# A change to a kernel

A Trainium2 kernel in Tile. Each change is traced through the code before it is run; then its result is given, and at the end why.

## The inputs

From the reference program:

~~~python
D_MODEL = 1024
BATCH = 1
SEQ = 256
DEPTH = 2
N_A = DEPTH // 2
N_B = DEPTH - N_A
HEAD_DIM = 64
MEM_LEN = 256
N_MEM_HEADS = 4
MEM_WIDTH = N_MEM_HEADS * HEAD_DIM
MIX_WIDTH = D_MODEL - MEM_WIDTH
CONV_CH = MIX_WIDTH
CONV_WIDTH = 31
N_FOX_HEADS = MIX_WIDTH // HEAD_DIM
D_FF = 2816
FFN_CONV_WIDTH = 3
BLOCK_Q = 128
RMS_EPS = 1e-6
LN_EPS = 1e-5
N_A_2 = DEPTH // 2
N_B_2 = DEPTH - N_A_2
PLE_DIM = 256
EPS = 1e-6
NEG = -1e30
BIG = 1e30
RET_HEADS = D_MODEL // 256
RET_QK_DIM = D_MODEL // RET_HEADS
RET_V_DIM = 2 * RET_QK_DIM
RET_QK_W = RET_HEADS * RET_QK_DIM
RET_V_W = RET_HEADS * RET_V_DIM
RET_CHUNK = 128
ROPE_BASE = 10000.0
NSA_DK = 128
NSA_DV = 128
NSA_W = 2 * D_MODEL
NSA_HEADS = NSA_W // NSA_DV
NSA_GROUPS = 4
NSA_HPG = NSA_HEADS // NSA_GROUPS
NSA_KV_W = NSA_GROUPS * NSA_DK
CMP_LEN = 32
CMP_STRIDE = 16
CMP_HIDDEN = 256
SEL_BLOCK = 64
N_SEL = 16
WIN = 512
Q_BLOCK = 128
_drawn_inputs = setup_inputs
def setup_inputs(seed=0):
    out = dict(first_inputs(seed))
    for name, value in second_inputs(seed + 1).items():
        if name != "x":
            out[name + "_2"] = value
    return out
def setup_inputs(seed=0):
    import zlib
    import numpy as np
    out = dict(_drawn_inputs(seed))
    spreads = {}
    factors = {'b_glu': 3.452,
     'ln_b': 3.761,
     'g_mem': 8.0,
     'ret_norm_2': 3.12,
     'ret_gn_2': 6.287,
     'kv_norm_2': 8.0,
     'cmp_pe_k_2': 8.0,
     'cmp_pe_v_2': 60.202,
     'nsa_norm_2': 8.0,
     'ple_norm_2': 42.734,
     'final_norm_2': 7.985}
    for name, (base, spread) in spreads.items():
        noise = np.random.default_rng([zlib.crc32(name.encode()), seed]).standard_normal(out[name].shape)
        drawn = base * np.exp(spread * noise) if base else spread * noise
        out[name] = __import__('jax').numpy.asarray(drawn.astype(out[name].dtype))
    for name, factor in factors.items():
        out[name] = (out[name] * factor).astype(out[name].dtype)
    return out
~~~

## The kernel

This version passes the check below. Parts that the changes do not touch are left out, as marked.

~~~python
from contextlib import ExitStack
import numpy as np
import concourse.bass as bass
import concourse.tile as tile
from concourse import mybir
from concourse._compat import with_exitstack
F32 = mybir.dt.float32
F32R = mybir.dt.float32r
AF = mybir.ActivationFunctionType
OP = mybir.AluOpType
AX = mybir.AxisListType
P = 128
T = 256
D = 1024
KD = D // P
NFF = 2816 // P
UNIT = 1024
NEG = -1e30
WBUFS = 6
LOOK = 4 * UNIT + 768
NSLOTS = 45
LATE = 7
NDEF = 5
ORDER = ["g0", "g1", "c0", "q", "g2", "c1", "M", "k0", "g3", "c2", "a", "g4", "c3", "g5", "c4", "c5", "e0", "k1", "L"]
NATIVE = ("a", "ag", "qm0_", "dg", "mk", "mv", "em0_")
GROUP = 4
GAPS = {"pg1_0": 512, "qm1_0": 512, "rg0_0": 512, "dn1_0": 512, "wo1_0": 512, "up1_0": 512}
XNORM = 2
LNACT = ((0, 1),)
YB = 4
ONEMEAN = ("ffn0", "ffn1")
RTB = 2
CMP = ["kc", "ks", "kw", "w1k", "vc", "vs", "w1v", "vw"]
EMB = 1
FEED1 = 1
TOKPOS = 2
NSCALE = 0
LOS = [("wo0_g", 1, 0), ("up0_0", 0, 0), ("up0_4", 4, 0), ("dn0_0", 5, 2), ("qm1_0", 5, 1),
       ("vb0", 4, 0), ("kb0", 3, 2), ("wo1_0", 2, 0), ("up1_0", 3, 1), ("dn1_0", 7, 5),
       ("rq0_0", 7, 1), ("ro0", 8, 4), ("pg0_0", 6, 2), ("kc0", 3, 0), ("w1k", 0, 0),
       ("vc0", 4, 2), ("ng0", 2, 1), ("pg1_0", 5, 2), ("em1_0", 5, 1)]
NLOAD = 1
XDVE = (1, 3, 5, 7)
PART = {"wo1_": (6, 7), "ro": (6, 12), "no": (2, 12)}
NPE = (5, 5, 5, 5, 5, 5)
NACT = (8, 9, 9, 9, 9, 8)
def _fm(w, order=None):
    k, n = w.shape
    a = w.reshape(k // P, P, n // P, P)
    if order is not None:
        a = a[order]
    return [a[:, :, c, :].transpose(1, 0, 2).reshape(P, k) for c in range(n // P)]
def _tm(w):
    k, n = w.shape
    return w.reshape(k // P, P, n).transpose(1, 0, 2).reshape(P, -1)
class Layout:
    def __init__(self):
        self.off, self.width = {}, {}
        self.gap, self.native = {}, set()
        self.n = 0
        self.parts = []
    def add(self, name, width, arr=None):
        self.off[name], self.width[name] = self.n, width
        self.n += width
        if arr is not None:
            assert arr.shape == (P, width), (name, arr.shape, width)
            self.parts.append(arr)
def weight_stream(I):
    L = Layout()
    def add(name, arr):
        gap = -L.n % UNIT if name == "wo0_g" else GAPS.get(name, 0)
        if gap:
            L.add(f"gap {name}", gap, np.zeros((P, gap), np.float32))
        L.gap[name] = gap
        if name.rstrip("0123456789") in NATIVE or name[:2] in ("mk", "mv"):
            L.native.update(range(L.n // UNIT, (L.n + arr.shape[1] - 1) // UNIT + 1))
        L.add(name, arr.shape[1], arr)
    wa = _fm(I["w_in_a"][0])
    kv = []
    for l in range(2):
        wm = I["w_mem_kv"][l]
        kv.append(_fm(wm[:, :256]) + [_tm(wm[:, 256:])])
    def glu(c):
        add(f"a{c}", wa[c])
        add(f"ag{c}", wa[6 + c])
    def conv(c):
        w = I["w_dw_a"][0]
        d = np.zeros((P, NPE[c], P), np.float32)
        if not NPE[c]:
            return
        for j in range(NPE[c]):
            d[np.arange(P), j, np.arange(P)] = w[j, P * c:P * c + P]
        add(f"dg{c}", d.reshape(P, -1))
    def mem_kv(l):
        for nm, a in zip((f"mk{l}_0", f"mk{l}_1", f"mv{l}"), kv[l]):
            add(nm, a)
    for op in ORDER:
        if op[0] == "e":
            for c, a in enumerate(_fm(I["ple_w_emb_2"][int(op[1])])):
                add(f"em{op[1]}_{c}", a)
        elif op[0] == "g":
            glu(int(op[1]))
        elif op[0] == "c":
            conv(int(op[1]))
        elif op[0] == "k":
            mem_kv(int(op[1]))
        elif op == "q":
            add("qm0_0", wa[12])
            add("qm0_1", wa[13])
    mem_first = [6, 7, 0, 1, 2, 3, 4, 5]
    def out(nm, w, order=None):
        n, kp = PART[nm]
        ch = _fm(w, order)
        for c in range(n):
            add(f"{nm}{c}", ch[c][:, :P * kp])
        for c in range(n):
            add(f"{nm}{c}b", ch[c][:, P * kp:])
        for c in range(n, KD):
            add(f"{nm}{c}", ch[c])
    ch = _fm(I["w_out"][0], mem_first)
    g = np.stack([c.reshape(P, KD, P) for c in ch[:GROUP]], axis=2)
    add("wo0_g", g.reshape(P, -1))
    for c in range(GROUP, KD):
        add(f"wo0_{c}", ch[c])
    ffn_stream(add, I, 0)
    wk = I["w_kvf"]
    wb = _fm(I["w_in_b"][0])
    for c in range(2):
        add(f"qm1_{c}", wb[6 + c])
    add("vb0", _tm(np.ascontiguousarray(wk[:, 768:1280])))
    add("vb1", _tm(np.ascontiguousarray(wk[:, 1280:1536])))
    kk = _fm(np.ascontiguousarray(wk[:, :768]))
    for c in range(6):
        add(f"kb{c}", kk[c])
# ... lines 135 to 137 left out
    r = I["ret_w_in_2"][0]
    rq, rk, rv, rg = _fm(r[:, :1024]), _fm(r[:, 1024:2048]), r[:, 2048:4096], _fm(r[:, 4096:])
    for h in range(4):
        for c in range(2):
# ... lines 142 to 151 left out
    for nm in CMP:
        if nm in ("kc", "ks", "kw", "vc"):
            for c, a in enumerate(_fm(six[("kc", "vc", "ks", "", "kw").index(nm)])):
                add(f"{nm}{c}", a)
        elif nm in ("vs", "vw"):
            add(nm, _tm(six[3 if nm == "vs" else 5]))
        else:
            add(nm, _tm(I["cmp_w1_k_2" if nm == "w1k" else "cmp_w1_v_2"]))
    wn = I["nsa_w_in_2"][0]
    nq, ng = _fm(wn[:, :2048]), _fm(wn[:, 2048:4096])
    for h in range(4):
        add(f"nq{h}", nq[h])
    for p in range(8):
        for h in (2 * p, 2 * p + 1):
            add(f"ng{h}", ng[h])
        if p < 6:
            for h in (2 * p + 4, 2 * p + 5):
                add(f"nq{h}", nq[h])
    out("no", I["nsa_w_out_2"][0])
    ple_stream(add, I, 1)
    pad = -L.n % UNIT
    if pad:
        add("pad", np.zeros((P, pad), np.float32))
    return L
def ffn_stream(add, I, l):
    up, dn = _fm(I["w_up"][l]), _fm(I["w_down"][l])
    for c in range(NFF):
        add(f"up{l}_{c}", up[c])
        add(f"uv{l}_{c}", up[NFF + c])
    for c in range(KD):
        add(f"dn{l}_{c}", dn[c])
def ple_stream(add, I, l):
    em, ga = _fm(I["ple_w_emb_2"][l]), _fm(I["ple_w_gate_2"][l])
    for c in range(KD):
        if f"e{l}" not in ORDER:
            add(f"em{l}_{c}", em[c])
        add(f"pg{l}_{c}", ga[c])
def params(I):
    L = Layout()
    def cols(name, v):
        v = np.asarray(v).reshape(-1)
        n = -(-v.size // P)
        a = np.zeros((n * P,), np.float32)
        a[:v.size] = v
        L.add(name, n, a.reshape(n, P).T)
    cols("g_mix0", I["g_mix"][0])
    cols("b_glu", I["b_glu"][0])
    L.add("ident", P, np.eye(P, dtype=np.float32))
    L.add("early", 0)
    cols("g_mem", I["g_mem"])
    cols("b_dw_a", I["b_dw_a"][0])
    w = I["w_dw_a"][0].reshape(31, 6, P)
    L.add("w_dw_a", 186, w.transpose(2, 1, 0).reshape(P, 186))
    L.add("mid", 0)
    cols("g_mix1", I["g_mix"][1])
    for l in range(2):
        cols(f"g_ffn{l}", I["g_ffn"][l])
    for nm in ("g_kv", "g_final", "kv_norm_2", "final_norm_2"):
        cols(nm, I[nm])
    cols("ret_norm", I["ret_norm_2"][0])
    cols("nsa_norm", I["nsa_norm_2"][0])
    for l in range(2):
        cols(f"ple_norm{l}", I["ple_norm_2"][l])
    cols("ln_g", I["ln_g"][0])
    cols("ln_b", I["ln_b"][0])
    for l in range(2):
        w = I["w_dw_f"][l].reshape(3, 2 * NFF, P)
        L.add(f"w_dw_f{l}", 6 * NFF, w.transpose(2, 1, 0).reshape(P, 6 * NFF))
        cols(f"b_dw_f{l}", I["b_dw_f"][l])
    bf = np.zeros(P, np.float32)
    bf[0:6], bf[32:38] = I["b_f"][0::2], I["b_f"][1::2]
    cols("b_f", bf)
    cols("ret_gn", I["ret_gn_2"][0])
    L.add("pe_k", 32, I["cmp_pe_k_2"].T)
    L.add("pe_v", 32, I["cmp_pe_v_2"].T)
    return L
def constants():
    L = Layout()
# ... lines 230 to 250 left out
def rope_decay():
    half = 128
    f32 = np.float32
    inv = np.power(f32(10000.0), -np.arange(half, dtype=f32) / f32(half)).astype(f32)
    ang = (np.arange(T, dtype=f32)[:, None] * inv[None, :]).astype(f32).astype(np.float64)
    cs = np.concatenate([np.cos(ang).T, np.sin(ang).T], axis=1).astype(np.float32)
# ... lines 257 to 259 left out
    for h in range(4):
        d = np.where(n >= m, np.exp(np.maximum(n - m, 0) * lg[h]) / 16.0, 0.0)
        dd.append(d.reshape(2, P, T).transpose(1, 0, 2).reshape(P, 2 * T))
    return cs, np.concatenate(dd, axis=1).astype(np.float32)
def small_weights(I):
    L = Layout()
    wf = np.zeros((D, 38), np.float32)
    wf[:, 0:6], wf[:, 32:38] = I["w_kvf"][:, 1536::2], I["w_kvf"][:, 1537::2]
    L.add("f", 304, _tm(wf))
    L.add("bg", 384, _tm(np.ascontiguousarray(I["nsa_w_in_2"][0][:, 4096:])))
    L.add("w2k", 256, _tm(I["cmp_w2_k_2"]))
    L.add("w2v", 256, _tm(I["cmp_w2_v_2"]))
    return L
def _chunks_t(a):
    t, d = a.shape
    return np.ascontiguousarray(a.T.reshape(d // P, P, t).transpose(1, 0, 2).reshape(P, -1))
class Slots:
    def __init__(self, pool, n):
        self.free, self.n = [], 0
        self.add(pool, n)
        self.low = n
    def add(self, pool, n):
        self.free += [pool.tile([P, 512], F32R, name=f"slot{i}") for i in range(self.n, self.n + n)]
        self.n += n
    def get(self):
        t = self.free.pop(0)
        self.low = min(self.low, len(self.free))
        return t
    def put(self, *ts):
        self.free.extend(ts)
class Split:
    def __init__(self, slot):
        self.slot = slot
        self.hi = slot[:, 0:256]
        self.lo = slot[:, 256:512]
@with_exitstack
def block_kernel(ctx, tc, A, out, WL, PL, CL, SL, stop=None, dbg=None):
    nc = tc.nc
    pe, act, dve, pool = nc.tensor, nc.scalar, nc.vector, nc.gpsimd
    const = ctx.enter_context(tc.tile_pool(name="const", bufs=1))
    wraw = ctx.enter_context(tc.tile_pool(name="wraw", bufs=4))
    wspl = ctx.enter_context(tc.tile_pool(name="wspl", bufs=WBUFS))
    fp = ctx.enter_context(tc.tile_pool(name="fp", bufs=2))
    tiny = ctx.enter_context(tc.tile_pool(name="tiny", bufs=4))
    dram = ctx.enter_context(tc.tile_pool(name="dram", bufs=1, space=bass.MemoryType.DRAM))
    psum = ctx.enter_context(tc.tile_pool(name="psum", bufs=1, space=bass.MemoryType.PSUM))
    slots = Slots(const, NSLOTS - LATE)
    cnt = [0]
    def name(p="t"):
        cnt[0] += 1
        return f"{p}{cnt[0]}"
    NBANK = {"acc": 3, "s": 2, "pt": 2, "o": 1}
    WIDE = ("acc", "acc", "acc", "s", "s", "pt", "pt")
    wide = [True, 0, ("acc", "acc", "pt", "acc", "pt")]
    def bank(tag=None):
        if tag is None:
            tag = "acc"
            if wide[0]:
                tag = wide[2][wide[1] % len(wide[2])]
                wide[1] += 1
        return psum.tile([P, 512], F32, tag=tag, name=name(tag), bufs=NBANK[tag])
    def f1(tag="f", w=256, bufs=8):
        return fp.tile([P, w], F32, tag=tag, name=name(tag), bufs=bufs)
# ... lines 323 to 326 left out
    def phase(nm):
        phases.close()
        if nm == "ffn0":
            slots.add(late.enter_context(tc.tile_pool(name="late", bufs=1)), LATE)
        cur[0] = phases.enter_context(tc.tile_pool(name=nm, bufs=1))
    def g1(tag, w=256, bufs=1):
        return cur[0].tile([P, w], F32, tag=tag, name=name(tag), bufs=bufs)
    def tn(w=2, rows=P):
        return tiny.tile([rows, w], F32, tag=f"tn{w}", name=name("tn"))
    def f32(ap):
        return ap.bitcast(F32)
    one = const.tile([P, 1], F32, name="one")
    pool.memset(one, 1.0)
    act.activation(one, one, AF.Tanh)
    par = const.tile([P, PL.n], F32, name="par")
    early = PL.off["early"]
    nc.sync.dma_start(par[:, 0:early], A["par"][:, 0:early])
    xall = const.tile([P, KD * T], F32, name="xall")
    x = [xall[:, T * k:T * k + T] for k in range(KD)]
    def pcol(nm, c=0):
        o = PL.off[nm] + c
        return par[:, o:o + 1]
    ws = A["ws"]
    NU = ws.shape[0]
    raw, whi, wlo = {}, {}, {}
    state = {"dma": 0, "split": 0, "next": 0}
    lo_from = [(WL.off[nm] // UNIT, n, ph) for nm, n, ph in LOS]
    def lo_on_pool(i):
        u, n, ph = [a for a in lo_from if a[0] <= i][-1]
        return n and (i - u) % n == ph
    def load(n):
        while state["dma"] < min(n, NU):
            i = state["dma"]
            if i in WL.native:
                raw[i] = wspl.tile([P, UNIT], F32, tag=("whi", "wlo")[i % 2], name=f"wf{i}")
            else:
                raw[i] = wraw.tile([P, UNIT], F32, tag="raw", name=f"raw{i}")
            nc.sync.dma_start(raw[i], ws[i])
            state["dma"] += 1
    def advance(off):
        u = off // UNIT
        ahead = (off + LOOK) // UNIT
        load(ahead + 4 if ahead else 1)
        while state["split"] < NU and state["split"] <= ahead:
            i = state["split"]
            if i in WL.native:
                state["split"] += 1
                continue
            whi[i] = wspl.tile([P, UNIT], F32R, tag="whi", name=f"whi{i}")
            wlo[i] = wspl.tile([P, UNIT], F32R, tag="wlo", name=f"wlo{i}")
            act.copy(whi[i], raw[i])
            on_pool = lo_on_pool(i)
            eng = pool if on_pool else dve
            eng.tensor_tensor(wlo[i], raw[i], f32(whi[i]), op=OP.subtract)
            state["split"] += 1
        for d in (raw, whi, wlo):
            for i in [i for i in d if i < u]:
                del d[i]
    def wblk(nm, o, n):
        off = WL.off[nm] + o
        assert off == state["next"] + (WL.gap[nm] if o == 0 else 0), nm
        state["next"] = off + n
        advance(off)
        u, c = divmod(off, UNIT)
        if u in WL.native:
            return raw[u][:, c:c + n], None
        return whi[u][:, c:c + n], wlo[u][:, c:c + n]
    tok = [xall[:, D * tt:D * tt + D] for tt in range(2)]
    for i in range(3):
        if i == TOKPOS:
            load(1)
        if i < 2:
            nc.sync.dma_start(tok[i], A["xtok"][i])
    load(NLOAD)
    mid = PL.off["mid"]
    nc.sync.dma_start(par[:, early:mid], A["par"][:, early:mid])
    advance(-LOOK)
    cst = const.tile([P, CL.n], F32, name="cst")
    def ccol(nm, n):
        o = CL.off[nm]
        return cst[:, o:o + n]
    ident = par[:, PL.off["ident"]:PL.off["ident"] + P]
    ones = const.tile([P, P], F32, name="ones")
    pool.memset(ones, 1.0)
    mhalf = const.tile([P, 2], F32, name="mhalf")
    pool.memset(mhalf, -0.5)
    def mm3(ps, ahi, alo, bhi, blo, start, stop):
        pe.matmul(ps, lhsT=ahi, rhs=bhi, start=start, stop=False)
        pe.matmul(ps, lhsT=ahi, rhs=blo, start=False, stop=False)
        pe.matmul(ps, lhsT=alo, rhs=bhi, start=False, stop=stop)
    def pv(ps, terms, start=True, stop=True):
        n = len(terms)
        for i, (ah, al, bh, bl) in enumerate(terms):
            pe.matmul(ps, lhsT=ah, rhs=bh, start=start and i == 0, stop=False)
            pe.matmul(ps, lhsT=al, rhs=bh, start=False, stop=False)
        for i, (ah, al, bh, bl) in enumerate(terms):
            pe.matmul(ps, lhsT=ah, rhs=bl, start=False, stop=stop and i == n - 1)
    def proj(ps, nm, X, start=True, stop=True):
        for k, s in enumerate(X):
            hi, lo = wblk(nm, P * k, P)
            if lo is None:
                pe.matmul(ps, lhsT=hi, rhs=s, start=start and k == 0, stop=stop and k == len(X) - 1)
                continue
            mm3(ps, hi, lo, s.hi, s.lo, start and k == 0, stop and k == len(X) - 1)
    def proj_tm(pss, nm, X, n):
        for k in range(len(X)):
            hi, lo = wblk(nm, n * k, n)
            for tt in range(2):
                c = slice(P * tt, P * tt + P)
                if lo is None:
                    pe.matmul(pss[tt], lhsT=X[k][:, c], rhs=hi, start=k == 0, stop=k == len(X) - 1)
                    continue
                pe.matmul(pss[tt], lhsT=X[k].hi[:, c], rhs=hi, start=k == 0, stop=False)
                pe.matmul(pss[tt], lhsT=X[k].hi[:, c], rhs=lo, start=False, stop=False)
                pe.matmul(pss[tt], lhsT=X[k].lo[:, c], rhs=hi, start=False, stop=k == len(X) - 1)
    def split(src, hi, lo):
        act.copy(hi, src)
        dve.tensor_tensor(lo, src, f32(hi), op=OP.subtract)
    def new_split(src):
        s = Split(slots.get())
        split(src, s.hi, s.lo)
        return s
    def scaled_split(src, col, eng=act):
        s = Split(slots.get())
        if eng is act:
            act.activation(s.hi, src, AF.Copy, scale=col)
        else:
            eng.tensor_scalar(s.hi, src, col, None, op0=OP.mult)
        dve.scalar_tensor_tensor(s.lo, src, col, f32(s.hi), op0=OP.mult, op1=OP.subtract)
        return s
    def free(*ss):
        for s in ss:
            slots.put(s.slot)
    class Rms:
        def __init__(self, name):
            self.name, self.acc, self.last = name, None, None
        def feed(self, src, col=None):
            if self.last is not None:
                pool.tensor_tensor(self.acc, self.acc, self.last, op=OP.add)
            first = self.acc is None
            q = f1("sqa", bufs=2) if first else f1("sq", bufs=3)
            if col is None:
                act.activation(q, src, AF.Square)
            else:
                act.activation(q, src, AF.Square, scale=col)
            if first:
                self.acc = q
            else:
                self.last = q
        def mean(self):
            if self.name in ONEMEAN and self.last is not None:
                pool.tensor_tensor(self.acc, self.acc, self.last, op=OP.add)
                self.last = None
            ps = bank("o")
            for tt in range(2):
                c = slice(P * tt, P * tt + P)
                one = self.last is None
                pe.matmul(ps[:, tt:tt + 1], lhsT=self.acc[:, c], rhs=ones[:, 0:1], start=True, stop=one)
                if not one:
                    pe.matmul(ps[:, tt:tt + 1], lhsT=self.last[:, c], rhs=ones[:, 0:1], start=False, stop=True)
            return ps[:, 0:2]
        def col(self, eps=1e-6):
            v = tn()
            dve.tensor_scalar(v, self.mean(), 1.0 / D, eps, op0=OP.mult, op1=OP.add)
            return rsqrt(v)
    def rsqrt(v, w=2):
        r = tn(w)
        pool.tensor_tensor(r, v, mhalf[:, 0:w], op=OP.pow)
        return r
    def spread(cols, keep=None, both=False):
        dg = f1("dg", 256, bufs=1)
        for tt in range(2):
            dve.tensor_scalar(dg[:, P * tt:P * tt + P], ident, cols[:, tt:tt + 1], None, op0=OP.mult)
        ps = bank("o")
        pe.matmul(ps[:, 0:256], lhsT=ones, rhs=dg, start=True, stop=True)
        rb = f1("rb", bufs=3) if keep is None else g1(keep)
        act.copy(rb, ps[:, 0:256])
        return (rb, ps[:, 0:256]) if both else rb
    def transpose(o, i):
        pe.transpose(o, i, ident)
    def residual(ps, k):
        dve.tensor_tensor(x[k], ps, x[k], op=OP.add)
    done = []
    def dump(nm, ap):
        if dbg is not None and nm in dbg:
            nc.sync.dma_start(dbg[nm], ap)
    SC64 = 0.125
    phase("conv")
    def token_stats(t, junk, ss, tt):
        c = ss[:, tt:tt + 1]
        act.activation(junk, t, AF.Square, accum_out=c)
        dve.tensor_scalar(c, c, 1.0 / D, 1e-6, op0=OP.mult, op1=OP.add)
        pool.tensor_tensor(c, c, mhalf[:, 0:1], op=OP.pow)
        return c
    r0 = tn()
    junk = wraw.tile([P, UNIT], F32, tag="raw", name="junk")
    for tt in range(2):
        r = token_stats(tok[tt], junk, r0, tt)
        if tt == XNORM:
            act.activation(tok[tt], tok[tt], AF.Copy, scale=r)
        else:
            dve.tensor_scalar(tok[tt], tok[tt], r, None, op0=OP.mult)
    X = []
    for k in range(KD):
        ps = bank()[:, 0:256]
        for tt in range(2):
            transpose(ps[:, P * tt:P * tt + P], tok[tt][:, P * k:P * k + P])
        t = g1("xf", bufs=8)
        if k in XDVE:
            dve.tensor_scalar(t, ps, pcol("g_mix0", k), None, op0=OP.mult)
        else:
            act.activation(t, ps, AF.Copy, scale=pcol("g_mix0", k))
        X.append(t)
    bgh = const.tile([P, 12], F32, name="bgh")
    o = PL.off["b_glu"]
    dve.tensor_scalar(bgh, par[:, o:o + 12], 0.5, None, op0=OP.mult)
    def scaled_chunk(ps, rb):
        t = f1()
        dve.tensor_tensor(t, ps, rb, op=OP.mult)
        return t
    def mem_k(l, c):
        ps = bank()[:, 0:256]
        proj(ps, f"mk{l}_{c}", M)
        k = pad_slots()
        pad_split(scaled_chunk(ps, rbm), k)
        return k
    def mem_v(l):
        V = []
        b2 = [bank()[:, 0:256], bank()[:, 0:256]]
        proj_tm(b2, f"mv{l}", M, 256)
        for tt in range(2):
            v = Split(slots.get())
            act.activation(v.hi, b2[tt], AF.Copy, scale=rmk[:, tt:tt + 1])
            dve.scalar_tensor_tensor(v.lo, b2[tt], rmk[:, tt:tt + 1], f32(v.hi), op0=OP.mult, op1=OP.subtract)
            V.append(v)
        return V
    def pad_slots():
        ss = [Split(slots.get()) for _ in range(2)]
        for e, t in enumerate(ss):
            pool.memset(f32(t.slot[64 - 64 * e:128 - 64 * e, :]), 0.0)
        return ss
    def pad_split(src, ss):
        for e, t in enumerate(ss):
            r = slice(64 * e, 64 * e + 64)
            split(src[r, :], t.hi[r, :], t.lo[r, :])
    def pair_split(ops):
        s = Split(slots.get())
        for e in range(2):
            r = slice(64 * e, 64 * e + 64)
            split(ops[r, 256 * e:256 * e + 256], s.hi[r, :], s.lo[r, :])
        return s
    def mem_attention(l, Q, K, V, tag="s"):
        O = []
        for p in range(2):
            ops = bank("o")
            for s in range(2):
                sb = bank(tag)
                for tt in range(2):
                    c = slice(P * tt, P * tt + P)
                    mm3(sb[:, 256 * tt:256 * tt + 256], Q[p].hi[:, c], Q[p].lo[:, c],
                        K[p][s].hi, K[p][s].lo, True, True)
                mx, sm, nb = tn(), tn(), tn()
                dve.tensor_reduce(mx, sb.rearrange("q (t k) -> q t k", t=2), axis=AX.X, op=OP.max)
                dve.tensor_scalar(nb, mx, -SC64, None, op0=OP.mult)
                pt = f1("p", 512, bufs=2)
                for tt in range(2):
                    act.activation(pt[:, 256 * tt:256 * tt + 256], sb[:, 256 * tt:256 * tt + 256], AF.Exp,
                                   bias=nb[:, tt:tt + 1], scale=SC64, accum_out=sm[:, tt:tt + 1])
                rc = tn()
                dve.reciprocal(rc, sm)
                for tt in range(2):
                    dve.tensor_scalar(pt[:, 256 * tt:256 * tt + 256], pt[:, 256 * tt:256 * tt + 256],
                                      rc[:, tt:tt + 1], None, op0=OP.mult)
                pb = bank("pt")
                for tt in range(2):
                    for kt in range(2):
                        transpose(pb[:, 256 * kt + P * tt:256 * kt + P * tt + P],
                                  pt[:, 256 * tt + P * kt:256 * tt + P * kt + P])
                hi, lo = slots.get(), slots.get()
                split(pb, hi, lo)
                vc = slice(P * p, P * p + P)
# ... lines 608 to 610 left out
                slots.put(hi, lo)
            O.append(pair_split(ops))
        return O
    def mem_q(l, X, rb):
        Q = []
        for c in range(2):
            ps = bank()[:, 0:256]
            proj(ps, f"qm{l}_{c}", X)
            Q.append(new_split(ps if rb is None else scaled_chunk(ps, rb)))
        return Q
    y = []
    def glu(c):
        pa, pg = bank()[:, 0:256], bank()[:, 0:256]
        proj(pa, f"a{c}", X)
        proj(pg, f"ag{c}", X)
        v = g1("vp", 286, bufs=2)
        pool.memset(v[:, 0:30], 0.0)
        tg, ta = f1(), f1()
        act.activation(tg, pg, AF.Tanh, bias=bgh[:, 6 + c:7 + c], scale=0.5)
        act.activation(ta, pa, AF.Identity, bias=bgh[:, c:c + 1], scale=0.5)
        dve.scalar_tensor_tensor(v[:, 30:286], tg, 1.0, ta, op0=OP.add, op1=OP.mult)
        return v
    def conv31(c, v):
        def w(j):
            return pcol("w_dw_a", 31 * c + j)
        ps = bank("s")[:, 0:256]
        for j in range(NPE[c]):
            pe.matmul(ps, lhsT=wblk(f"dg{c}", P * j, P)[0], rhs=v[:, j:j + 256], start=j == 0, stop=j == NPE[c] - 1)
        ja = 31 - NACT[c]
        acc, acc2 = g1("y", bufs=YB), g1("cvc", bufs=2)
        act.activation(acc2, v[:, ja:ja + 256], AF.Identity, scale=w(ja), bias=pcol("b_dw_a", c))
        for j in range(ja + 1, 31):
            t = g1("cvt", bufs=2)
            act.activation(t, v[:, j:j + 256], AF.Copy, scale=w(j))
            pool.tensor_tensor(acc2, acc2, t, op=OP.add)
        for j in range(NPE[c], ja):
            dve.scalar_tensor_tensor(ps, v[:, j:j + 256], w(j), ps, op0=OP.mult, op1=OP.add)
        dve.tensor_tensor(acc, ps, acc2, op=OP.add)
        y.append(acc)
        if c % 2:
            pb = bank()
            for tt in range(2):
# ... lines 653 to 655 left out
                dve.bn_stats(bst[tt][:, c // 2, :], pb[:, 256 * tt:256 * tt + 256])
            yn.append(xall[:, 256 * (c - 1):256 * (c + 1)])
            if c < 5:
                act.copy(yn[-1], pb)
                pb = yn[-1]
            yt.append(pb)
    M, Km = [], []
    rmk = const.tile([P, 2], F32, name="rmk")
    def mem_in():
        nonlocal rbm
        for tt in range(2):
            t = wraw.tile([P, UNIT], F32, tag="raw", name=name("tok"))
            nc.sync.dma_start(t, A["mtok"][tt])
            token_stats(t, t, rmk, tt)
        rbm = spread(rmk, keep="rbm")
        for k in range(KD):
            mk = g1("mem", bufs=8)
            nc.sync.dma_start(mk, A["memt"][:, T * k:T * k + T])
            act.activation(mk, mk, AF.Copy, scale=pcol("g_mem", k))
            M.append(mk)
        nc.sync.dma_start(par[:, mid:PL.n], A["par"][:, mid:PL.n])
        nc.sync.dma_start(cst, A["cst"])
    rbm = None
    bst = [tiny.tile([P, 3, 6], F32, tag="bst", name=name("bst"), bufs=2) for _ in range(2)]
    Y, yt, yn = [], [], []
    def layer_norm():
        mv = tn(4)
        for tt in range(2):
            dve.bn_aggr(mv[:, 2 * tt:2 * tt + 2], bst[tt])
        mvv = mv.rearrange("p (t a) -> p t a", a=2)
        ve, nm = tn(), tn()
        dve.tensor_scalar(ve, mvv[:, :, 1], 1e-5, None, op0=OP.add)
        rl = rsqrt(ve)
        dve.scalar_tensor_tensor(nm, mvv[:, :, 0], -1.0, rl, op0=OP.mult, op1=OP.mult)
        for j in range(3):
            for tt in range(2):
                o, i = (t[:, 256 * tt:256 * tt + 256] for t in (yn[j], yt[j]))
                r, n = rl[:, tt:tt + 1], nm[:, tt:tt + 1]
                if (j, tt) in LNACT:
                    act.activation(o, i, AF.Identity, scale=r, bias=n)
                else:
                    dve.tensor_scalar(o, i, r, n, op0=OP.mult, op1=OP.add)
            for c in (2 * j, 2 * j + 1):
                ps = bank()[:, 0:256]
                for tt in range(2):
                    o = 256 * tt + P * (c % 2)
                    transpose(ps[:, P * tt:P * tt + P], yn[j][:, o:o + P])
                t = f1()
                act.activation(t, ps, AF.Silu, scale=pcol("ln_g", c), bias=pcol("ln_b", c))
                Y.append(new_split(t))
        for k in range(0, KD, 2):
            nc.sync.dma_start(xall[:, T * k:T * k + 2 * T], A["xt"][:, T * k:T * k + 2 * T])
    def load_p(l, native=False):
        E = []
        for c in range(2):
            t = f1()
            nc.sync.dma_start(t, A["pt"][:, 512 * l + 256 * c:512 * l + 256 * c + 256])
            E.append(t if native else new_split(t))
        return E
    def ple_emb(l):
        E = load_p(l, native=True)
        emb[l] = dram.tile([P, KD * T], F32, name=f"emb{l}")
        for o in range(0, KD, 2):
            ps = bank()
            for e in range(2):
                proj(ps[:, T * e:T * e + T], f"em{l}_{o + e}", E)
            t = g1("em", 512, bufs=EMB)
            act.copy(t, ps)
            nc.sync.dma_start(emb[l][:, T * o:T * o + 512], t)
    emb = {}
    vs = {}
    for op in ORDER:
        if op[0] == "e":
            ple_emb(int(op[1]))
        elif op[0] == "g":
            vs[op[1]] = glu(int(op[1]))
        elif op[0] == "c":
            conv31(int(op[1]), vs.pop(op[1]))
        elif op == "M":
            mem_in()
        elif op == "q":
            Qm = mem_q(0, X, None)
        elif op == "L":
            layer_norm()
        elif op[0] == "k":
            l = int(op[1])
            Km, Vm = [mem_k(l, 0), mem_k(l, 1)], mem_v(l)
        elif op == "a":
            Om = mem_attention(0, Qm, Km, Vm, "acc")
            free(*Qm, *Km[0], *Km[1], *Vm)
    wide[2] = WIDE
    def out_part(nm, o, H):
        ps = bank()[:, 0:256]
        proj(ps, f"{nm}{o}", H[:PART[nm][1]], stop=False)
        return ps
    def out_proj(nm, H, gains, stats, held=None):
        G = [[] for _ in gains]
        n, kp = PART.get(nm, (0, 0))
        held = held or []
        for o in range(KD):
            if n == 0 and o < len(held):
                ps = held[o]
            elif o < n:
                if o == 0:
                    for a in range(len(held), n):
                        held.append(out_part(nm, a, H))
                ps = held[o]
                proj(ps, f"{nm}{o}b", H[kp:], start=False)
            else:
                ps = bank()[:, 0:256]
                proj(ps, f"{nm}{o}", H)
            residual(ps, o)
            if not FEED1:
                for i, g in enumerate(gains):
                    G[i].append(scaled_split(x[o], pcol(g, o) if isinstance(g, str) else g[:, o:o + 1]))
            for s, g in stats:
                s.feed(x[o], None if g is None else pcol(g, o))
            if FEED1:
                for i, g in enumerate(gains):
                    G[i].append(scaled_split(x[o], pcol(g, o) if isinstance(g, str) else g[:, o:o + 1]))
        return G
    def ffn(l, X, st, gains, stats):
# ... lines 778 to 780 left out
        w, b = f"w_dw_f{l}", f"b_dw_f{l}"
        def half(nm, c, ch, nrm):
            ps = bank()[:, 0:256]
            proj(ps, f"{nm}{l}_{c}", XN if nrm else X)
            u = ps
            if not nrm:
                u = f1()
                dve.tensor_tensor(u, ps, rb, op=OP.mult)
            a = g1("ca", bufs=4)
            act.activation(a, u, AF.Identity, scale=pcol(w, 3 * ch + 2), bias=pcol(b, ch))
            dve.scalar_tensor_tensor(a[:, 1:256], u[:, 0:255], pcol(w, 3 * ch + 1), a[:, 1:256], op0=OP.mult, op1=OP.add)
            dve.scalar_tensor_tensor(a[:, 2:256], u[:, 0:254], pcol(w, 3 * ch), a[:, 2:256], op0=OP.mult, op1=OP.add)
            return a
        rb = spread(st.col())
        XN = []
        for c in range(NFF):
            nrm = c >= NDEF
            if c and not nrm:
                per = KD // (NDEF - 1)
                for k in range(per * (c - 1), per * c):
                    t = f1()
                    dve.scalar_tensor_tensor(t, x[k], pcol(f"g_ffn{l}", k), rb, op0=OP.mult, op1=OP.mult)
                    XN.append(new_split(t))
            if c == NDEF:
                free(*X)
            g = half("up", c, c, nrm)
            s = g1("cs", bufs=2)
            act.activation(s, g, AF.Silu)
            v = half("uv", c, NFF + c, nrm)
            t = g1("ch", bufs=2)
            dve.tensor_tensor(t, s, v, op=OP.mult)
            h.append(new_split(t))
        free(*XN)
        G = out_proj(f"dn{l}_", h, gains, stats)
# ... lines 815 to 817 left out
    held = [bank()[:, 0:256] for _ in range(GROUP)]
    for k, h in enumerate(Om + Y):
        for c, ps in enumerate(held):
            hi, lo = wblk("wo0_g", P * (GROUP * k + c), P)
            mm3(ps, hi, lo, h.hi, h.lo, k == 0, k == KD - 1)
    (X,) = out_proj("wo0_", Om + Y, ["g_ffn0"], [(st, None)], held)
    free(*Om, *Y)
# ... lines 825 to 830 left out
    r1k = const.tile([P, 2], F32, name="r1k")
    dve.tensor_copy(r1k, r1)
    Qm = mem_q(1, X, rb1)
    XK = [scaled_split(x[k], pcol("g_kv", k)) for k in range(KD)]
    def small(nm):
        o, n = SL.off[nm], SL.width[nm]
        t = f1("p", 512, bufs=2)[:, 0:n]
        nc.sync.dma_start(t, A["sw"][:, o:o + n])
        hi, lo = slots.get(), slots.get()
        split(t, hi[:, 0:n], lo[:, 0:n])
        return hi, lo
    phase("fox")
    wf = small("f")
    FR = 38
    psf = bank()
    for k in range(KD):
        c = slice(FR * k, FR * k + FR)
        mm3(psf[0:FR, 0:256], wf[0][:, c], wf[1][:, c], XK[k].hi, XK[k].lo, k == 0, k == KD - 1)
    slots.put(*wf)
    z = f1()
    dve.tensor_tensor(z[0:FR, :], psf[0:FR, 0:256], rb1[0:FR, :], op=OP.mult)
    dve.tensor_scalar(z[0:FR, :], z[0:FR, :], pcol("b_f")[0:FR, :], None, op0=OP.add)
    za, zl = f1(), f1()
    act.activation(za[0:FR, :], z[0:FR, :], AF.Abs)
    act.activation(za[0:FR, :], za[0:FR, :], AF.Exp, scale=-1.0)
    act.activation(za[0:FR, :], za[0:FR, :], AF.Ln, bias=1.0)
    dve.scalar_tensor_tensor(zl[0:FR, :], z[0:FR, :], 0.0, za[0:FR, :], op0=OP.min, op1=OP.subtract)
    onesT = const.tile([FR, T], F32, name="onesT")
    pool.memset(onesT, 1.0)
    cl = f1()
    dve.tensor_tensor_scan(cl[0:FR, :], onesT, zl[0:FR, :], 0.0, op0=OP.mult, op1=OP.add)
    c8s, ch = slots.get(), slots.get()
    pool.memset(f32(c8s), 0.0)
    act.activation(ch[0:FR, 0:256], cl[0:FR, :], AF.Copy, scale=-8.0)
    c8 = c8s.rearrange("p (t e k) -> p t e k", t=2, e=2)
    for e in range(2):
        r = slice(32 * e, 32 * e + 6)
        hv, cv = (t.rearrange("p (t k) -> p t k", t=2) for t in (f32(ch[r, 0:256]), cl[r, :]))
        act.copy(c8[0:6, :, e, :], hv)
        dve.scalar_tensor_tensor(c8[32:38, :, e, :], cv, -8.0, hv, op0=OP.mult, op1=OP.subtract)
    slots.put(ch)
    pickr = const.tile([P, 6], F32R, name="pickr")
    act.copy(pickr, ccol("pick", 6))
    causal = ccol("causal", P)
    wide[0] = False
    Om = mem_attention(1, Qm, Km, Vm)
    free(*Qm, *Km[0], *Km[1], *Vm)
    VB = [[], []]
    for i, n in ((0, 512), (1, 256)):
        b2 = [bank()[:, 0:n], bank()[:, 0:n]]
        proj_tm(b2, f"vb{i}", XK, n)
        for tt in range(2):
            hi, lo = slots.get(), slots.get()
            act.activation(hi[:, 0:n], b2[tt], AF.Copy, scale=r1k[:, tt:tt + 1])
            dve.scalar_tensor_tensor(lo[:, 0:n], b2[tt], r1k[:, tt:tt + 1], f32(hi[:, 0:n]), op0=OP.mult, op1=OP.subtract)
            VB[tt].append((hi, lo))
    PT = [slots.get() for _ in range(3)]
    QB, OB = {}, []
    kpad = [(slots.get(), slots.get()) for _ in range(2)]
    def kview(t):
        return t.rearrange("p (t e k) -> p t e k", t=2, e=2)
# ... lines 892 to 895 left out
    def fox_qk(p):
        ps = bank()[:, 0:256]
        proj(ps, f"kb{p}", XK)
        t = scaled_chunk(ps, rb1).rearrange("p (t k) -> p t k", t=2)
        for e in range(2):
            r = slice(64 * e, 64 * e + 64)
            split(t[r], *(kview(a)[r, :, e, :] for a in kpad[p % 2]))
        ps = bank()[:, 0:256]
        proj(ps, f"qb{p}", X)
        QB[p] = new_split(scaled_chunk(ps, rb1))
    def fox_pair(p):
        Q, (kh, kl) = QB[p], kpad[p % 2]
        pick = pickr[:, p:p + 1].broadcast_to([P, P])
        s0, s1 = bank("s")[:, 0:256], bank("s")
        for tt, o in enumerate((s0, s1)):
            n = 256 * tt + 256
            c = slice(P * tt, P * tt + P)
            pe.matmul(o, lhsT=pick, rhs=c8s[:, 0:n], start=True, stop=False)
            mm3(o, Q.hi[:, c], Q.lo[:, c], kh[:, 0:n], kl[:, 0:n], False, True)
        yield
        v0 = s0.rearrange("p (e k) -> p e k", e=2)
# ... lines 917 to 923 left out
        dve.tensor_scalar(nb, mx, -SC64, None, op0=OP.mult)
        pa, pb = g1("pa", 256, bufs=2), f1("p", 512, bufs=2)
        p0 = pa.rearrange("p (e k) -> p e k", e=2)
        p1 = pb.rearrange("p (t e k) -> p e t k", t=2, e=2)
# ... lines 928 to 959 left out
    def step(g):
        try:
            next(g)
            return True
        except StopIteration:
            return False
# ... lines 966 to 984 left out
    gfr = const.tile([P, KD], F32, name="gfr")
# ... lines 986 to 994 left out
    rr = const.tile([P, 2], F32, name="rr")
# ... lines 996 to 1022 left out
    YR = []
    def ret_head(h):
        Q = rotary("rq", h)
        K = rotary("rk", h)
# ... lines 1027 to 1031 left out
        V = []
# ... lines 1033 to 1043 left out
        pt = f1("p", 512, bufs=2)
        dve.tensor_tensor(pt, sb, dm, op=OP.mult)
# ... lines 1046 to 1048 left out
        G = []
        def gate(c):
            ps = bank()[:, 0:256]
            proj(ps, f"rg{h}_{c}", X)
            t = scaled_chunk(ps, rbr)
            g = g1("rg", bufs=4)
            act.activation(g, t, AF.Silu)
            G.append(g)
# ... lines 1057 to 1059 left out
        for nt in range(2):
# ... lines 1061 to 1064 left out
            bs = tiny.tile([P, 6], F32, tag="bs6", name=name("bs"))
# ... lines 1066 to 1101 left out
    def ple(l, X, st, gains, stats, then=None):
        E = [] if l in emb else load_p(l)
        rb = None
        G = [[] for _ in gains]
# ... lines 1106 to 1132 left out
    XN, XK = ple(0, X, st, ["nsa_norm", "kv_norm_2"], [st1])
# ... lines 1134 to 1137 left out
    r3k = const.tile([P, 2], F32, name="r3k")
    dve.tensor_copy(r3k, r3)
    def cmp_in(nm, pe_nm):
# ... lines 1141 to 1146 left out
        S = []
# ... lines 1148 to 1162 left out
    KH = [(slots.get(), slots.get()) for _ in range(4)]
    def keys(nm, o):
        for g in range(4):
            ps = bank()[:, 0:256]
            proj(ps, f"{nm}{g}", XK)
            t = scaled_chunk(ps, rb3)
            tv = t.rearrange("p (t k) -> p t k", t=2)
            hv, lv = (KH[g][j].rearrange("p (t b) -> p t b", t=2)[:, :, o:o + P] for j in range(2))
            split(tv, hv, lv)
    def cmp_hidden(S, nm):
        ps = bank()
# ... lines 1174 to 1193 left out
    def kcw(g, j):
        return kcp[g // 2][j][:, 256 * (g % 2):256 * (g % 2) + 224]
    def cmp_keys(S):
        HK = cmp_hidden(S, "w1k")
        w2 = small("w2k")
        ps = bank()[:, 0:60]
# ... lines 1200 to 1210 left out
    VN = {}
    def values(b, nm):
        if not VN:
            VN.update({(g, tt): Split(slots.get()) for g in range(4) for tt in range(2)})
        b2 = [bank(), bank()]
        proj_tm(b2, nm, XK, 512)
        for tt in range(2):
            for g in range(4):
                hi, lo = (t[:, P * b:P * b + P] for t in (VN[g, tt].hi, VN[g, tt].lo))
                src = b2[tt][:, P * g:P * g + P]
                act.activation(hi, src, AF.Copy, scale=r3k[:, tt:tt + 1])
                dve.scalar_tensor_tensor(lo, src, r3k[:, tt:tt + 1], f32(hi), op0=OP.mult, op1=OP.subtract)
    vt = f1("sqa", bufs=2)[0:60, 0:P]
    def cmp_values(S):
        HV = cmp_hidden(S, "w1v")
        w2 = small("w2v")
        ps = bank()[0:60, 0:128]
        for c in range(2):
            wc = slice(P * c, P * c + P)
            mm3(ps, HV[:, 60 * c:60 * c + 60], HV[:, 128 + 60 * c:188 + 60 * c], w2[0][:, wc], w2[1][:, wc],
                c == 0, c == 1)
        slots.put(HV, *w2)
        act.copy(vt, ps)
# ... lines 1234 to 1253 left out
    VC = (slots.get(), slots.get())
# ... lines 1255 to 1269 left out
    bg = const.tile([P, 2, 48], F32, name="bgate")
# ... lines 1271 to 1274 left out
    QN, YN = {}, []
    class Half:
        def __init__(self, hi, lo, e):
            self.hi, self.lo = (t[:, 256 * e:256 * e + 256] for t in (hi, lo))
            self.slot = lo if e else hi
    def pair_of(src):
        hi, lo = slots.get(), slots.get()
        split(src, hi, lo)
        return [Half(hi, lo, e) for e in range(2)]
    def two(m):
        return m.unsqueeze(1).broadcast_to([P, 2, 256])
    def nsa_pair_in(nm, p, tag, bufs):
        ps = bank()
        for e in range(2):
            proj(ps[:, 256 * e:256 * e + 256], f"{nm}{2 * p + e}", XN)
        t = g1(tag, 512, bufs=bufs)
        dve.tensor_tensor(t.rearrange("p (e q) -> p e q", e=2), ps.rearrange("p (e q) -> p e q", e=2), two(rb3),
                          op=OP.mult)
        return t
    def nsa_q(p):
        t = nsa_pair_in("nq", p, "nq", 1)
        QN[2 * p], QN[2 * p + 1] = pair_of(t)
    pcz = [const.tile([P, 2, 4, 32], F32, name=f"pcz{i}") for i in range(1)]
    for t in pcz:
        pool.memset(t, 0.0)
    PCT = {}
    cmask, cvalid = ccol("cmask", 30), ccol("cvalid", 30)
    def bcast(m):
        return m.rearrange("p (t n) -> p t n", t=2).unsqueeze(2).broadcast_to([P, 2, 4, 15])
    def nsa_cmp(g):
# ... lines 1305 to 1317 left out
        mx, sm, rc = (tiny.tile([P, 2, 4], F32, tag="c8", name=name("c8"), bufs=6) for _ in range(3))
# ... lines 1319 to 1337 left out
    GN = {}
    def nsa_gate(p):
        zt = nsa_pair_in("ng", p, "ng", 3)
        th = g1("th", 512)
        act.activation(th, zt, AF.Tanh, scale=0.5)
        dve.scalar_tensor_tensor(zt, th, 1.0, zt, op0=OP.add, op1=OP.mult)
        GN[p] = zt
    def scale(t, col):
        if NSCALE:
            pool.tensor_scalar(t, t, col, 1.0, op0=OP.mult, op1=OP.mult)
        else:
            dve.tensor_scalar(t, t, col, None, op0=OP.mult)
    def nsa_pair(p):
        g = p // 2
        i0 = 2 * (p % 2)
        Q = [QN[2 * p], QN[2 * p + 1]]
# ... lines 1354 to 1402 left out
        V = [[[t[:, P * (1 - b):P * (1 - b) + P] for t in (VN[g, kt].hi, VN[g, kt].lo)] for kt in range(2)]
# ... lines 1404 to 1455 left out
    def final_gain(k):
        t = g1("xg", bufs=8)
        act.activation(t, x[k], AF.Copy, scale=pcol("final_norm_2", k))
        xg.append(t)
# ... lines 1460 to 1471 left out
def pack(inputs):
    I = {k: np.asarray(v) for k, v in inputs.items()}
# ... lines 1474 to 1492 left out
def kernel(**inputs):
    import concourse.bacc as bacc
    from concourse.bass_utils import run_bass_kernel_spmd
    arrays, layouts = pack(inputs)
    nc = bacc.Bacc("TRN2", target_bir_lowering=False, num_devices=1)
    aps = {k: nc.dram_tensor(k, a.shape, mybir.dt.from_np(a.dtype), kind="ExternalInput").ap() for k, a in arrays.items()}
    out = nc.dram_tensor("out", (P, KD * T), F32, kind="ExternalOutput").ap()
    with tile.TileContext(nc, schedule_with_timeline_sim=True) as tc:
        block_kernel(tc, aps, out, *layouts)
    r = run_bass_kernel_spmd(nc, [arrays], core_ids=[0])
    o = r.results[0]["out"]
    return np.ascontiguousarray(o.reshape(P, KD, T).transpose(2, 1, 0).reshape(1, T, D))
~~~

## The check

Each version is built for the chip and then run in the instruction-level simulator with its race detector on. The run must end, and the outputs must be finite and agree with the reference within bounds. A version can fail by a data race, a semaphore race, a deadlock, NaN or inf, wrong values, a read of memory that it has not written, or a refusal by the build. The simulator fills memory that was never written with NaN and refuses most reads of bytes that still belong to an earlier tile. Tile gives a tile its slot at its first write; tiles of one tag take their slots in the order in which the code first writes them, while other ready work may be reordered; a deadlock over slots is found when the kernel is built.

## Change 1, to the kernel above

~~~diff
--- before.py
+++ after.py
@@ -21,7 +21,8 @@
 NSLOTS = 45
 LATE = 7
 NDEF = 5
-ORDER = ["g0", "g1", "c0", "q", "g2", "c1", "M", "k0", "g3", "c2", "a", "g4", "c3", "g5", "c4", "c5", "e0", "k1", "L"]
+ORDER = ["e0a", "g0", "g1", "c0", "g2", "c1", "g3", "c2", "g4", "c3", "g5", "c4", "q", "c5", "M", "k0", "e0b", "a", "k1",
+         "L"]
 NATIVE = ("a", "ag", "qm0_", "dg", "mk", "mv", "em0_")
 GROUP = 4
 GAPS = {"pg1_0": 512, "qm1_0": 512, "rg0_0": 512, "dn1_0": 512, "wo1_0": 512, "up1_0": 512}
@@ -33,7 +34,7 @@
 CMP = ["kc", "ks", "kw", "w1k", "vc", "vs", "w1v", "vw"]
 EMB = 1
 FEED1 = 1
-TOKPOS = 2
+TOKPOS = 3
 NSCALE = 0
 LOS = [("wo0_g", 1, 0), ("up0_0", 0, 0), ("up0_4", 4, 0), ("dn0_0", 5, 2), ("qm1_0", 5, 1),
        ("vb0", 4, 0), ("kb0", 3, 2), ("wo1_0", 2, 0), ("up1_0", 3, 1), ("dn1_0", 7, 5),
@@ -43,7 +44,7 @@
 XDVE = (1, 3, 5, 7)
 PART = {"wo1_": (6, 7), "ro": (6, 12), "no": (2, 12)}
 NPE = (5, 5, 5, 5, 5, 5)
-NACT = (8, 9, 9, 9, 9, 8)
+NACT = (10, 11, 11, 11, 11, 10)
 def _fm(w, order=None):
     k, n = w.shape
     a = w.reshape(k // P, P, n // P, P)
@@ -56,7 +57,7 @@
 class Layout:
     def __init__(self):
         self.off, self.width = {}, {}
-        self.gap, self.native = {}, set()
+        self.gap, self.native, self.last = {}, set(), True
         self.n = 0
         self.parts = []
     def add(self, name, width, arr=None):
@@ -65,14 +66,20 @@
         if arr is not None:
             assert arr.shape == (P, width), (name, arr.shape, width)
             self.parts.append(arr)
+def half(op):
+    return range(0, KD // 2) if op[2] == "a" else range(KD // 2, KD)
+def is_native(name):
+    return name.rstrip("0123456789") in NATIVE or name[:2] in ("mk", "mv")
 def weight_stream(I):
     L = Layout()
     def add(name, arr):
-        gap = -L.n % UNIT if name == "wo0_g" else GAPS.get(name, 0)
+        native = is_native(name)
+        gap = -L.n % UNIT if native != L.last else GAPS.get(name, 0)
+        L.last = native
         if gap:
             L.add(f"gap {name}", gap, np.zeros((P, gap), np.float32))
         L.gap[name] = gap
-        if name.rstrip("0123456789") in NATIVE or name[:2] in ("mk", "mv"):
+        if native:
             L.native.update(range(L.n // UNIT, (L.n + arr.shape[1] - 1) // UNIT + 1))
         L.add(name, arr.shape[1], arr)
     wa = _fm(I["w_in_a"][0])
@@ -96,8 +103,9 @@
             add(nm, a)
     for op in ORDER:
         if op[0] == "e":
-            for c, a in enumerate(_fm(I["ple_w_emb_2"][int(op[1])])):
-                add(f"em{op[1]}_{c}", a)
+            em = _fm(I["ple_w_emb_2"][int(op[1])])
+            for c in half(op):
+                add(f"em{op[1]}_{c}", em[c])
         elif op[0] == "g":
             glu(int(op[1]))
         elif op[0] == "c":
@@ -183,7 +191,7 @@
 def ple_stream(add, I, l):
     em, ga = _fm(I["ple_w_emb_2"][l]), _fm(I["ple_w_gate_2"][l])
     for c in range(KD):
-        if f"e{l}" not in ORDER:
+        if f"e{l}a" not in ORDER:
             add(f"em{l}_{c}", em[c])
         add(f"pg{l}_{c}", ga[c])
 def params(I):
@@ -397,6 +405,8 @@
             load(1)
         if i < 2:
             nc.sync.dma_start(tok[i], A["xtok"][i])
+    e0 = const.tile([P, 2 * T], F32, name="e0")
+    nc.sync.dma_start(e0, A["pt"][:, 0:2 * T])
     load(NLOAD)
     mid = PL.off["mid"]
     nc.sync.dma_start(par[:, early:mid], A["par"][:, early:mid])
@@ -705,17 +715,18 @@
                 Y.append(new_split(t))
         for k in range(0, KD, 2):
             nc.sync.dma_start(xall[:, T * k:T * k + 2 * T], A["xt"][:, T * k:T * k + 2 * T])
-    def load_p(l, native=False):
+    def load_p(l):
         E = []
         for c in range(2):
             t = f1()
             nc.sync.dma_start(t, A["pt"][:, 512 * l + 256 * c:512 * l + 256 * c + 256])
-            E.append(t if native else new_split(t))
+            E.append(new_split(t))
         return E
-    def ple_emb(l):
-        E = load_p(l, native=True)
-        emb[l] = dram.tile([P, KD * T], F32, name=f"emb{l}")
-        for o in range(0, KD, 2):
+    def ple_emb(l, chunks):
+        if l not in emb:
+            emb[l] = dram.tile([P, KD * T], F32, name=f"emb{l}")
+        E = [e0[:, T * c:T * c + T] for c in range(2)]
+        for o in chunks[::2]:
             ps = bank()
             for e in range(2):
                 proj(ps[:, T * e:T * e + T], f"em{l}_{o + e}", E)
@@ -726,7 +737,7 @@
     vs = {}
     for op in ORDER:
         if op[0] == "e":
-            ple_emb(int(op[1]))
+            ple_emb(int(op[1]), half(op))
         elif op[0] == "g":
             vs[op[1]] = glu(int(op[1]))
         elif op[0] == "c":
~~~

### Trace

**1. The diff, hunk by hunk.**
- ORDER: `e0` becomes `e0a` (first) and `e0b`. `q` moves before `c5`, and `M`, `k0` move after it. It touches the weight order, PSUM bank rotation, slots and tags `vp`, `mem`, `raw`.
- `TOKPOS = 3`: the loading loop over `range(3)`.
- `NACT` rises to 10 or 11: the `ja` split in `conv31`, tags `cvc` and `cvt`.
- `Layout.last`, `is_native`: the gap rule in `weight_stream`.
- Stream emission of `em0_*` in halves, and the test `f"e{l}a"` in `ple_stream`.
- New const tile `e0`, `[P, 2*T]` F32, filled by a sync DMA.
- `load_p` loses `native`; `ple_emb(l, chunks)` reads `e0` and creates `emb[l]` once.

**2. Weight order and gaps.** Does the consumption order still meet `assert off == state["next"] + ...`? Both producer and consumer walk ORDER. Widths: `e0a` 4*256 = 1024; each glu 2048; each `dg` 640; `q` 2048; each `k` 1024+1024+2048 = 4096; `e0b` 1024. Ends: e0a 1024, g1 5120, c0 5760, g2 7808, c1 8448, g3 10496, c2 11136, g4 13184, c3 13824, g5 15872, c4 16512, q 18560, c5 19200, k0 23296, e0b 24320, k1 28416. `last` starts True, and every name up to `mv1` is native, so no gap arises. `wo0_g` flips it: the gap is 256, starting at 28672 (unit 28). No later printed name is native (`em1_0` strips to `em1_`), so the remaining gaps come from `GAPS` as before. `em0_4` follows `mv0` on both sides. Some of `weight_stream` is left out, but its printed loops agree. The assert holds.

**3. `half` as a name.** `ffn` defines its own `half`, and `rope_decay` has a local `half = 128`. Both are local scopes. The calls in `weight_stream` and at the kernel's ORDER loop reach the module function: `range(0,4)` and `range(4,8)`. `chunks[::2]` gives 0,2 and 4,6, with column ranges `T*o : T*o+512` covering `emb[0]` 0..2047 exactly once. The second call keeps the same DRAM tile through `if l not in emb`.

**4. TOKPOS.** With 3, `i == TOKPOS` never holds. `load(NLOAD)` = `load(1)` still fetches unit 0 before `advance(-LOOK)`, where u = -5 and ahead = 0. Unit 0 is native and holds `em0_0..3`. The first `wblk("em0_0", 0, 128)` has off 0, next 0, ahead 4, and loads units below 8. This closes with `raw[0]` present.

**5. Who writes `e0`?** `nc.sync.dma_start(e0, A["pt"][:, 0:2 * T])` writes all 512 columns. The old reads for l = 0 were columns 0:256 and 256:512, the same data. Operands of the matmul are F32 SBUF on both sides. Tile orders the DMA before the matmuls.

**6. Parameters before M.** `mem_in` fetches `par[:, mid:]` and `cst`. Users before it: `glu` uses `bgh` (early part), and `conv31` uses `w_dw_a` and `b_dw_a`, both between early and mid and loaded beforehand. `ln_g`, `ln_b` are read in `layer_norm`, after M. Part of `conv31` is left out; the printed reads are covered.

**7. Tag `vp`, two buffers.** g0, g1 hold both; c0 ends with v0, g2 takes it; c1, g3; c2, g4; c3, g5; c4, then q and c5. Never more than two are live. For `conv31(1)`, NACT 11 gives ja = 20: PE takes 0..4, DVE 5..19, ACT 20..30. All 31 taps are covered once. c0 and c5: ja = 21, likewise.

**8. Raw buffers around M.** Could weight units occupy `raw` before the token tiles? At the last `dg5` block off = 19072, ahead = 23, units below 27 are loaded, all native. The token tiles take `raw` after `junk`. In `e0b` at off 24192, ahead = 28 and load reaches 31, four raw tiles after the token tiles retire. In `k1` raw 32 needs raw 28's split, which writes `whi[28]`. Near off 28288 the `whi` slots serve units 26, 28..32, six in all. No cycle appears.

**9. The bank held from c5 to L.** At c = 5, `pb` stays in PSUM as `yt[2]`. Does having k0, e0b and the attention in that window starve a tag? `acc` has 3, `pt` 2. The rotation `("acc","acc","pt","acc","pt")` never gives two `pt` in a row, so a pair such as `b2` needs at most one `pt` or two `acc`, and one held bank leaves that much. The attention needs one `acc` and one `pt` at a time. Slots of a tag come from the free ones, so the held bank only narrows the pool.

**10. Split slots.** 38 exist in this phase. Qm 2, Km 4, Vm 2, attention temporaries 2 and Om 2 are live first; later Km 4, Vm 2, Om 2, Y 6. No exhaustion.

**11. SBUF space.** `e0` is a const tile of 2048 bytes, live throughout, and no buffer count is lowered. `load_p` used tag `f`, which keeps its 8 buffers. Sum per partition during `conv`:
- const: slots 38*2048 = 77824; par 881 columns (taking `ret_gn` as 16) = 3524; xall 8192; ones 512; onesT 1024; `pcz` 1024; `bgate` 384; small tiles about 148. Total about 92632. With `e0`: 94680.
- wraw 4*4096 = 16384; wspl 12*4096 = 49152. Running: 160216.
- fp: f 8192, sqa 2048, sq 3072, dg 1024, rb 3072, p 4096 = 21504. Running: 181720.
- tiny: several tags of small tiles, near 1000 with rounding. Running: about 182700.
- conv: xf 8192, vp 2288, y 4096, cvc 2048, cvt 2048, rbm 1024, mem 8192, em 2048 = 29936. Running: about 212636.
- cst: `constants` is left out, but `causal` 128, `pick` 6, `cmask` 30 and `cvalid` 30 are read from it, at least 776 bytes. Total at least about 213412.

The Trainium skill's SBUF page gives 224 KiB active less 16 KiB of descriptor scratch, about 208 KiB = 212992. The sum is over by some 420 bytes before the unseen part of `cst`.

**12. Does the sum agree with the passing code?** Without `e0` it is about 211364 plus the rest of `cst`, which fits with at most about 1.6 KiB to spare. The code itself points the same way: `LATE = 7` moves 14336 bytes of slots out of this phase. They would fit under 224 KiB, so the limit in force is near 208 KiB. `EMB = 1` is also the smallest setting. A spare below 2048 bytes does not take `e0`. One doubt remains: if const tiles first made after `conv` (onesT, pcz, bgate) did not count in this phase, about 2.5 KiB would return.

**13. Weighing.** Stream order, operand writers, banks, tags and raw buffers all close. The one finding is space: `e0` adds 2 KiB to the `conv` phase, where the count leaves less than that. It would be met at the build, ahead of any run. The forecast is a refusal for lack of SBUF space, with the uncertainty of step 12.

Verdict before the run: the build refuses it (chance of passing: 36 in 100).

### Result

The version was refused by the build.

~~~text
ValueError: Not enough space for pool "conv" with 29.25 kb per partition, max_allocated=0 in MemoryType.SB. There was 28.3125 kb per partition left
  Pool allocated at kernel.py:339
  line 1512, in kernel: block_kernel(tc, aps, out, *layouts)
~~~

## Trying a fix

Step 11 found this fault: the `const` tile `e0` adds 2 KiB, so pool "conv" needs 29.25 kb and has 28.3125. The missing 960 bytes must come from slots idle then; `e0` in the phase pool and `LATE = 8` also spare later phases.

~~~diff
--- before.py
+++ after.py
@@ -20,5 +20,5 @@
 LOOK = 4 * UNIT + 768
 NSLOTS = 45
-LATE = 7
+LATE = 8
 NDEF = 5
 ORDER = ["e0a", "g0", "g1", "c0", "g2", "c1", "g3", "c2", "g4", "c3", "g5", "c4", "q", "c5", "M", "k0", "e0b", "a", "k1",
@@ -406,6 +406,4 @@
         if i < 2:
             nc.sync.dma_start(tok[i], A["xtok"][i])
-    e0 = const.tile([P, 2 * T], F32, name="e0")
-    nc.sync.dma_start(e0, A["pt"][:, 0:2 * T])
     load(NLOAD)
     mid = PL.off["mid"]
@@ -523,4 +521,6 @@
     SC64 = 0.125
     phase("conv")
+    e0 = g1("e0", 2 * T)
+    nc.sync.dma_start(e0, A["pt"][:, 0:2 * T])
     def token_stats(t, junk, ss, tt):
         c = ss[:, tt:tt + 1]
~~~

Pool "conv" grows to 31.25 kb, while `const` loses `e0` and one slot, which leaves 32.3125 kb. From `ffn0` on, the eighth late slot replaces the one taken from `const`, so later phases have the space of the passing kernel. The 37 early slots exceed the printed peak near 22: X 8, Om and Y 8, Km and Vm 6. What remains is a second fault that the refusal hid, in the new order or its banks. Chance of passing: 85 in 100.

The patched version passed the check.

The pass confirms that the space suffices and that the refusal hid no second fault that the check finds; the patched version was not run on a chip. It cures the fault for the check and keeps the new `ORDER`, giving up one early slot. That the bytes "must come from slots" is false: loading `pt` into two tiles of tag `f` in each call of `ple_emb`, as the kernel did before the change, needs no new space; that version was not run. The three hunks were tested only together.

## Why change 1 failed

Pools take fixed space per partition, and a `const` tile counts in every phase, also before its first use and after its last. The capacity rule comes from the message, the sizes from the code with each row padded to a multiple of 32 bytes. Before the change the same `conv` tiles fitted with 1088 bytes to spare, less than the 2048 that `e0` adds.

On a chip. The build refuses this version, so no program exists and nothing reaches a chip.

The trace in hindsight. The forecast was right. Step 11 decided it, by charging the 2048 bytes of `e0` against the `conv` phase.

Step 11 leaves out the 32-byte padding in several figures. In the const sum, par takes 3552 bytes and not 3524, and the nine small const tiles that the code prints take more than 148. In `conv` the false figure is "vp 2288", and with it "= 29936": two rows of 1144 bytes, each padded to 1152, take 2304, and the pool takes 29952. Its total of at least 213412, some 420 bytes over, is a lower bound, because `constants` is left out and the small tiles are estimated.

Step 12's bound of "at most about 1.6 KiB to spare" holds. Its doubt about const tiles first made after `conv` is likely settled, since counting them gives a total close to the message. Step 9 leans on the partly left-out `mem_attention` and step 7 on `conv31`; neither carried the verdict, and the patched version passed with both as traced.

To carry over. When a change adds a tile to a pool that lives for the whole kernel, add up the fullest phase with 32-byte padding and compare the new bytes with what is spare there; a tile that only one phase uses can go in that phase's pool, which spares the other phases, but the space it needs there must still be found.
